# A change to a kernel

A Trainium2 kernel in Tile for eight cores. Each change is traced through the code before it is run; then its result is given, and at the end why.

## The inputs

From the reference program:

~~~python
D_MODEL = 1024
BATCH = 1
SEQ = 2048
DEPTH = 1
D_INNER = 2 * D_MODEL
GLA_WIDTH = D_INNER // 2
MLSTM_WIDTH = D_INNER - GLA_WIDTH
GLA_HEADS = 4
GLA_KEY_WIDTH = GLA_WIDTH // 2
GLA_DK = GLA_KEY_WIDTH // GLA_HEADS
GLA_DV = GLA_WIDTH // GLA_HEADS
GLA_GATE_RANK = 16
GLA_GATE_TAU = 16.0
MLSTM_HEADS = 4
MLSTM_DH = MLSTM_WIDTH // MLSTM_HEADS
QKV_BLOCK = 4
QKV_NBLOCKS = MLSTM_WIDTH // QKV_BLOCK
CONV_WIDTH = 4
CHUNK = 64
EPS = 1e-6
SPLIT_SIZES = (GLA_KEY_WIDTH, GLA_KEY_WIDTH, GLA_WIDTH, GLA_WIDTH, GLA_GATE_RANK, MLSTM_WIDTH, MLSTM_WIDTH)
PROJ_WIDTH = sum(SPLIT_SIZES)
kernel_name = "hymba_style_gla_mlstm_hybrid"
_first_inputs = setup_float32
_narrow_inputs = setup_float32
~~~

The reference program's inputs, by name, type and shape, before any split over the cores:

~~~text
x: bfloat16 [1, 2048, 1024]
norm_g: bfloat16 [1024]
w_in: bfloat16 [1024, 5136]
w_gla_gate_up: bfloat16 [16, 512]
b_gla_gate: bfloat16 [512]
gla_norm_g: bfloat16 [4, 256]
conv_w: bfloat16 [4, 1024]
conv_b: bfloat16 [1024]
w_q_m: bfloat16 [256, 4, 4]
w_k_m: bfloat16 [256, 4, 4]
w_v_m: bfloat16 [256, 4, 4]
w_igate: bfloat16 [3072, 4]
b_igate: bfloat16 [4]
w_fgate: bfloat16 [3072, 4]
b_fgate: bfloat16 [4]
mlstm_norm_g: bfloat16 [4, 256]
mlstm_skip: bfloat16 [1024]
w_out: bfloat16 [2048, 1024]
final_norm_g: bfloat16 [1024]
~~~

## The kernel

This version passes the check below. Parts that the changes do not touch are left out, as marked.

~~~python
import contextlib
import numpy as np
import concourse.bass as bass
import concourse.tile as tile
from concourse import mybir
from concourse.libnrt import (
    PhysicalAddress,
    get_dma_mask_from_physical,
    logical_to_physical_core_id,
)
BF = mybir.dt.bfloat16
F32 = mybir.dt.float32
I32 = mybir.dt.int32
ACT = mybir.ActivationFunctionType
OP = mybir.AluOpType
POOL = mybir.EngineType.Pool
GROUPS = [list(range(8))]
T = 1024
NT = 8
EPS = 1e-6
def input_shard_spec():
    return {}
def _const_tables():
    j = np.arange(128)[:, None]
    i = np.arange(128)[None, :]
    ident = (j == i).astype(np.float32)
    tri = (j <= i).astype(np.float32)
    pbias = np.where(j <= i, 0.0, 1e30).astype(np.float32)
    blk = (j // 4 == i // 4).astype(np.float32)
    ones = np.ones((128, 128), np.float32)
    cmask = np.full((128, 16), -1e30, np.float32)
    for m in range(16):
        cmask[m, :m] = 0.0
    cmask[16:, :] = 0.0
    sel7 = np.zeros((128, 128), np.float32)
    sel7[7, :] = 1.0
    common = np.concatenate([ident, tri, pbias, blk, ones, cmask, sel7], axis=1)
    half = np.zeros((2, 128, 9), np.float32)
    for f in range(2):
        half[f, :, 0] = f
        for c in range(8):
            half[f, f * 8 + c, 1 + c] = 1.0
    return common, half.reshape(256, 9)
def kernel(tc: tile.TileContext, ins: dict, outs: list) -> None:
    nc = tc.nc
    x, w_in, w_out = ins["x"][0], ins["w_in"], ins["w_out"]
    out = outs[0][0]
    common_np, half_np = _const_tables()
    common_d = nc.inline_tensor(common_np, name="ctab")
    half_d = nc.inline_tensor(half_np, name="htab")
    pid = nc.partition_id()
    h = pid // 2
    hf = pid % 2
    v, s, g, pe, sy = nc.vector, nc.scalar, nc.gpsimd, nc.tensor, nc.sync
    st = contextlib.ExitStack()
    with st:
        P = st.enter_context(tc.sbuf_pool(name="persist", bufs=1))
        W = st.enter_context(tc.sbuf_pool(name="work", bufs=2))
        J = st.enter_context(tc.sbuf_pool(name="junkp", bufs=2))
        F4 = st.enter_context(tc.sbuf_pool(name="f4", bufs=4))
        T2 = st.enter_context(tc.sbuf_pool(name="t2", bufs=6))
        W4 = st.enter_context(tc.sbuf_pool(name="w4", bufs=5))
        PA = st.enter_context(tc.psum_pool(name="pa", bufs=4))
        PB = st.enter_context(tc.psum_pool(name="pb", bufs=2))
        def bank(dt=F32):
            return PA.tile([128, 512 if dt == F32 else 1024], dt, tag="bank", name="bank")
        def two():
            return PB.tile([128, 2, 512], F32, tag="two", name="two")
        grecv = P.tile([128, 8, 16], F32, name="grecv")
        recvS = P.tile([128, 770], BF, name="recvS")
        orecv = [P.tile([128, 2, 8, 64], BF, name=f"orecv{r}") for r in range(4)]
        xall = P.tile([128, 8, 1024], BF, name="xall")
        uT = P.tile([128, 8, T], BF, name="uT")
        yrecv = [xall, uT]
        cc = st.enter_context(
            tc.collective(
                replica_groups=GROUPS,
                shared_outs=[grecv[:], recvS[:]] + [o[:] for o in orecv] + [xall[:], uT[:]],
                sems=8,
            )
        )
        xv = x[bass.ds(hf * 1024, 1024), :].rearrange("(t p) d -> p t d", p=128)
        sy.dma_start(out=xall[:, 0:1, :], in_=xv[:, 0:1, :])
        sy.dma_start(out=xall[:, 1:2, :], in_=xv[:, 1:2, :])
        sy.dma_start(out=xall[:, 2:4, :], in_=xv[:, 2:4, :])
        ident = P.tile([128, 128], F32, name="ident")
        s.dma_start(out=ident[:], in_=common_d[:, 0:128])
        vecb = P.tile([128, 25], BF, name="vecb")
        s.dma_start(out=vecb[:, 0:8], in_=ins["norm_g"][:].rearrange("(t p) -> p t", p=128))
        halo = J.tile([3, 1024], BF, tag="junk", name="halo")
        s.dma_start(out=halo[:], in_=x[bass.ds(hf * 1021, 3), :])
        htab = P.tile([128, 9], F32, name="htab_s")
        s.dma_start(out=htab[:], in_=half_d[bass.ds(hf * 128, 128), :])
        def wload(name, off, n):
            wt = (W4.tile([128, 8, n], BF, tag="w4", name=name) if n == 256
                  else T2.tile([128, 8, n], BF, tag="t2", name=name))
            sy.dma_start(out=wt[:], in_=w_in[:, bass.ds(off, n)].rearrange("(k p) n -> p k n", p=128))
            return wt
        wxm = wload("wxm", 3088 + h * 256, 256)
        sy.dma_start(out=xall[:, 4:6, :], in_=xv[:, 4:6, :])
        sy.dma_start(out=xall[:, 6:8, :], in_=xv[:, 6:8, :])
        for t in range(2):
            g.dma_start(out=vecb[:, 8 + t * 4 : 12 + t * 4],
                        in_=ins["conv_w"][:, bass.ds(h * 256 + t * 128, 128)].rearrange("k p -> p k"))
        for off, n, src in [
            (16, 2, ins["conv_b"][bass.ds(h * 256, 256)].rearrange("(t p) -> p t", p=128)),
            (18, 2, ins["mlstm_skip"][bass.ds(h * 256, 256)].rearrange("(t p) -> p t", p=128)),
            (20, 2, ins["mlstm_norm_g"][bass.ds(h, 1), :].rearrange("a (t p) -> p (a t)", p=128)),
            (22, 2, ins["gla_norm_g"][bass.ds(h, 1), :].rearrange("a (t p) -> p (a t)", p=128)),
            (24, 1, ins["b_gla_gate"][bass.ds(h * 128, 128)].rearrange("(t p) -> p t", p=128)),
        ]:
            g.dma_start(out=vecb[:, off : off + n], in_=src)
        bd4 = P.tile([128, 6, 4], BF, name="bd4")
        for q, nm in enumerate(("w_q_m", "w_k_m", "w_v_m")):
            g.dma_start(
                out=bd4[:, q * 2 : q * 2 + 2, :],
                in_=ins[nm][bass.ds(h * 64, 64), :, :]
                .rearrange("n d e -> (n d) e")
                .rearrange("(t p) e -> p t e", p=128),
            )
        ctab = P.tile([128, common_np.shape[1] - 128], F32, name="ctab_s")
        s.dma_start(out=ctab[:], in_=common_d[:, 128:])
        wg4 = P.tile([128, 2, 3, 2, 4], BF, name="wg4")
        for gi, nm in enumerate(("w_igate", "w_fgate")):
            for q in range(3):
                g.dma_start(
                    out=wg4[:, gi, q, :, :],
                    in_=ins[nm][bass.ds(q * 1024 + h * 256, 256), :].rearrange("(t p) e -> p t e", p=128),
                )
        bg = P.tile([128, 2], BF, name="bg")
        for gi, nm in enumerate(("b_igate", "b_fgate")):
            g.dma_start(out=bg[:, gi : gi + 1], in_=ins[nm][bass.ds(h, 1)].partition_broadcast(128))
        wup = P.tile([16, 128], BF, name="wup")
        g.dma_start(out=wup[:], in_=ins["w_gla_gate_up"][:, bass.ds(h * 128, 128)])
        wvr = W4.tile([128, 8, 272], BF, tag="w4", name="wvr")
        sy.dma_start(out=wvr[:, :, 256:272], in_=w_in[:, 3072:3088].rearrange("(k p) n -> p k n", p=128))
        sy.dma_start(out=wvr[:, :, 0:256],
                     in_=w_in[:, bass.ds(1024 + h * 256, 256)].rearrange("(k p) n -> p k n", p=128))
        wk = wload("wk", 512 + h * 128, 128)
        wzg = wload("wzg", 2048 + h * 256, 256)
        wzm = wload("wzm", 4112 + h * 256, 256)
        wq = wload("wq", h * 128, 128)
        wouts = P.tile([128, 16, 1024], BF, name="wouts")
        fg = P.tile([128, 1024], BF, name="fg")
        sy.dma_start(out=fg[:], in_=ins["final_norm_g"][:].partition_broadcast(128))
        for q in range(4):
            sy.dma_start(out=wouts[:, q * 4 : q * 4 + 4, :],
                         in_=w_out[q * 512 : (q + 1) * 512, :].rearrange("(k p) n -> p k n", p=128))
        trif = ctab[:, 0:128]
        pbias = ctab[:, 128:256]
        blkf = ctab[:, 256:384]
        onesf = ctab[:, 384:512]
        cmask = ctab[0:16, 512:528]
        sel7 = ctab[0:16, 528:656]
        idf = ident[:]
        flag = htab[:, 0:1]
        idb = P.tile([128, 128], BF, name="idb")
        v.tensor_copy(out=idb[:], in_=idf)
        trii = trif.bitcast(I32)
        epsb = P.tile([128, 1], F32, name="epsb")
        v.memset(epsb[:], EPS)
        oneb = P.tile([128, 1], F32, name="oneb")
        v.memset(oneb[:], 1.0)
        vec = P.tile([128, 25], F32, name="vec")
        v.tensor_copy(out=vec[:, 0:8], in_=vecb[:, 0:8])
        g.tensor_copy(out=vec[:, 8:25], in_=vecb[:, 8:25])
        ssq = P.tile([128, 9], F32, name="ssq")
        rstd = P.tile([128, 9], F32, name="rstd")
        hT = P.tile([128, 8, 3], BF, name="hT")
        def rms_stats(dst, src, n, t):
            junk = J.tile([128, 1024], BF, tag="junk", name="junk")
            if t % 2 == 0:
                s.activation(junk[0:n, :], src, ACT.Square, accum_out=dst)
            else:
                v.scalar_tensor_tensor(out=junk[0:n, :], in0=src, scalar=1.0, in1=src,
                                       op0=OP.mult, op1=OP.mult, accum_out=dst)
        def rstd_of(dst, src, inv_n, n=128):
            i = s.activation(dst, src, ACT.Sqrt, bias=epsb[0:n, :], scale=inv_n)
            v.reciprocal(out=dst, in_=dst)
            return i
        def transposes(t0):
            for t in (t0, t0 + 1):
                rms_stats(ssq[:, t : t + 1], xall[:, t, :], 128, t)
            last = rstd_of(rstd[:, t0 : t0 + 2], ssq[:, t0 : t0 + 2], 1.0 / 1024)
            for t in (t0, t0 + 1):
                eng = v if t % 2 == 0 else g
                eng.tensor_scalar(out=xall[:, t, :], in0=xall[:, t, :], scalar1=rstd[:, t : t + 1],
                                  scalar2=None, op0=OP.mult)
            for kk in range(2):
                bk = bank(BF)
                for k2 in range(4):
                    for t in range(2):
                        pe.transpose(bk[:, k2 * 256 + t * 128 : k2 * 256 + (t + 1) * 128],
                                     xall[:, t0 + t, (kk * 4 + k2) * 128 : (kk * 4 + k2 + 1) * 128], idb[:])
                for k2 in range(4):
                    k = kk * 4 + k2
                    dst = uT[:, k, t0 * 128 : t0 * 128 + 256]
                    src = bk[:, k2 * 256 : (k2 + 1) * 256]
                    if k2 % 2 == 0:
                        s.activation(dst, src, ACT.Copy, scale=vec[:, k : k + 1])
                    else:
                        v.tensor_scalar(out=dst, in0=src, scalar1=vec[:, k : k + 1], scalar2=None, op0=OP.mult)
            return last
        xmT = P.tile([128, 2, 3 + T], BF, name="xmT")
        cT = P.tile([128, 2, T], BF, name="cT")
        def xm_stage(n):
            for t in range(2):
                bk = bank()
                for k in range(8):
                    pe.matmul(bk[:], wxm[:, k, t * 128 : (t + 1) * 128], uT[:, k, n * 512 : (n + 1) * 512],
                              start=(k == 0), stop=(k == 7))
                v.tensor_copy(out=xmT[:, t, 3 + n * 512 : 3 + (n + 1) * 512], in_=bk[:])
        transposes(0)
        transposes(2)
        hn = J.tile([3, 1024], BF, tag="junk", name="hn")
        rms_stats(ssq[0:3, 8:9], halo[:], 3, 0)
        rstd_of(rstd[0:3, 8:9], ssq[0:3, 8:9], 1.0 / 1024, 3)
        v.tensor_scalar(out=hn[:], in0=halo[:], scalar1=rstd[0:3, 8:9], scalar2=flag[0:3, :],
                        op0=OP.mult, op1=OP.mult)
        hb = bank(BF)
        for k in range(8):
            pe.transpose(hb[:, k * 4 : k * 4 + 3], hn[:, k * 128 : (k + 1) * 128], idb[0:3, 0:3])
        v.tensor_tensor(out=hT[:], in0=hb[:, 0:32].rearrange("p (k c) -> p k c", c=4)[:, :, 0:3],
                        in1=vec[:, 0:8].unsqueeze(2).to_broadcast([128, 8, 3]), op=OP.mult)
        xm_stage(0)
        hps = bank()
        for t in range(2):
            for k in range(8):
                pe.matmul(hps[:, t * 4 : t * 4 + 3], wxm[:, k, t * 128 : (t + 1) * 128], hT[:, k, :],
                          start=(k == 0), stop=(k == 7))
        v.tensor_copy(out=xmT[:, :, 0:3], in_=hps[:, 0:8].rearrange("p (t c) -> p t c", c=4)[:, :, 0:3])
# ... lines 232 to 234 left out
        dg = P.tile([128, 2, 4, 128], BF, name="dg")
        for t in range(2):
            for k in range(4):
                g.tensor_scalar(out=dg[:, t, k, :], in0=idb[:], scalar1=vec[:, 8 + t * 4 + k : 9 + t * 4 + k],
                                scalar2=None, op0=OP.mult)
        bd = P.tile([128, 6, 128], BF, name="bd")
        for q in range(6):
            g.tensor_tensor(
                out=bd[:, q, :].rearrange("p (n e) -> p n e", e=4),
                in0=blkf.rearrange("p (n e) -> p n e", e=4),
                in1=bd4[:, q, :].unsqueeze(1).to_broadcast([128, 32, 4]), op=OP.mult)
        bdt_ps = bank(BF)
        for q in range(6):
            pe.transpose(bdt_ps[:, q * 128 : (q + 1) * 128], bd[:, q, :], idb[:])
        bdt = J.tile([128, 1024], BF, tag="junk", name="bdt")
        v.tensor_copy(out=bdt[:, 0:768], in_=bdt_ps[:, 0:768])
        def bdq(q):
            return bdt[:, q * 128 : (q + 1) * 128]
        wg_ps = bank()
        for t in range(2):
            pe.matmul(wg_ps[:, t * 8 : t * 8 + 8], bdq(t), wg4[:, :, 0, t, :], start=True, stop=False)
            pe.matmul(wg_ps[:, t * 8 : t * 8 + 8], bdq(2 + t), wg4[:, :, 1, t, :], start=False, stop=True)
            pe.matmul(wg_ps[:, 16 + t * 8 : 24 + t * 8], bdq(4 + t), wg4[:, :, 2, t, :], start=True, stop=True)
        for t in range(2):
            pe.matmul(wg_ps[:, 128 + t * 128 : 256 + t * 128], bdq(2 + t), bdq(t), start=True, stop=True)
        wgc = P.tile([128, 32], BF, name="wgc")
        v.tensor_copy(out=wgc[:], in_=wg_ps[:, 0:32])
        kq = P.tile([128, 2, 128], BF, name="kq")
        v.tensor_scalar(out=kq[:].rearrange("p t c -> p (t c)"), in0=wg_ps[:, 128:384], scalar1=1.0 / 16,
                        scalar2=None, op0=OP.mult)
        with tc.issue_after(last_sqrt.ins):
            for n in range(2):
                for t in range(2):
                    bk = bank()
                    for k in range(4):
                        pe.matmul(bk[:], dg[:, t, k, :], xmT[:, t, n * 512 + k : n * 512 + k + 512],
                                  start=(k == 0), stop=(k == 3))
                    s.activation(cT[:, t, n * 512 : (n + 1) * 512], bk[:], ACT.Silu, bias=vec[:, 16 + t : 17 + t])
        gps = bank()
        for c in range(NT):
            gsl = gps[:, c * 8 : c * 8 + 8]
            for t in range(2):
                pe.matmul(gsl, cT[:, t, c * 128 : (c + 1) * 128], wgc[:, t * 8 : t * 8 + 8], start=(t == 0), stop=False)
            for t in range(2):
                pe.matmul(gsl, xmT[:, t, 3 + c * 128 : 3 + (c + 1) * 128], wgc[:, 16 + t * 8 : 24 + t * 8],
                          start=False, stop=(t == 1))
        gpart = P.tile([128, 4, 2, 8, 2], F32, name="gpart")
        for a in range(2):
            v.tensor_copy(out=gpart[:, :, a, :, :],
                          in_=gps[:, 0:64].rearrange("p (c q e) -> p e c q", c=8, q=2))
        inc = cc.remote_dma_broadcast_einops(
            grecv[:], gpart[:].rearrange("p e a c q -> p (e a c q)"), remote_sem=cc.sems[0],
            rearrange="R p (S q) -> S p R q", sizes={"q": 16})
        cc.wait_inc(cc.sems[0], inc, acquire=[grecv[:]])
        vg = P.tile([128, NT, 256], BF, name="vg")
        rtok = P.tile([128, NT, 16], BF, name="rtok")
        for t in range(NT):
            bk = bank()
            for k in range(8):
                pe.matmul(bk[:, 0:272], uT[:, k, t * 128 : (t + 1) * 128], wvr[:, k, :],
                          start=(k == 0), stop=(k == 7))
            v.tensor_copy(out=rtok[:, t, :], in_=bk[:, 256:272])
# ... lines 297 to 300 left out
        rT = T2.tile([16, T], BF, tag="t2", name="rT")
        v.tensor_copy(out=rT[:], in_=rps[0:16, :])
        gsum = P.tile([128, 2, 8, 2], F32, name="gsum")
# ... lines 304 to 306 left out
        ia = P.tile([128, 16], F32, name="ia")
        zf = P.tile([128, 16], F32, name="zf")
# ... lines 309 to 311 left out
        nab = F4.tile([128, T + 16], F32, tag="f4", name="nab")
        zmn = F4.tile([128, T], F32, tag="f4", name="zmn")
        Sp = F4.tile([128, T], F32, tag="f4", name="Sp")
# ... lines 315 to 323 left out
        lf = P.tile([128, 16], F32, name="lf")
# ... lines 325 to 330 left out
        rf = P.tile([128, 9], F32, name="rf")
        v.tensor_copy(out=rf[:, 0:8], in_=Sp3[:, :, 63])
        v.tensor_copy(out=rf[:, 8:9], in_=Sp[:, T - 1 : T])
        df = F4.tile([128, T], F32, tag="f4", name="df")
        v.tensor_tensor(out=df[:].rearrange("p (c t) -> p c t", t=128), in0=Sp3,
                        in1=rf[:, 0:8].unsqueeze(2).to_broadcast([128, 8, 128]), op=OP.subtract)
        ke = T2.tile([128, T], BF, tag="t2", name="ke")
        s.activation(ke[:], df[:], ACT.Exp, scale=1.0 / 16)
        eg2 = P.tile([128, 16], F32, name="eg2")
# ... lines 340 to 344 left out
        qe = T2.tile([128, T], BF, tag="t2", name="qe")
        def proj(wt, col, dstfn):
            tw = two()
            for n in range(2):
                for k in range(8):
                    pe.matmul(tw[:, n, :], wt[:, k, col : col + 128], uT[:, k, n * 512 : (n + 1) * 512],
                              start=(k == 0), stop=(k == 7))
            dstfn(tw[:].rearrange("p n t -> p (n t)"))
        kg = P.tile([128, T], BF, name="kg")
        proj(wk, 0, lambda ps: v.tensor_tensor(out=kg[:], in0=ps, in1=ke[:], op=OP.mult))
        ktk = T2.tile([128, T], BF, tag="t2", name="ktk")
# ... lines 356 to 359 left out
        Q = P.tile([128, 2, 256], F32, name="Q")
        Rb = P.tile([128, 8, 256], BF, name="Rb")
        sendS = P.tile([128, 770], BF, name="sendS")
# ... lines 363 to 372 left out
        tot = P.tile([128, 16], F32, name="tot")
        v.tensor_copy(out=tot[:], in_=bps[:, 16:32])
        inc_ = P.tile([128, 16], F32, name="inc_")
        zero16 = P.tile([128, 16], F32, name="zero16")
        v.memset(zero16[:], 0.0)
        v.tensor_tensor_scan(out=inc_[:], data0=tot[:], data1=zero16[:], initial=0.0, op0=OP.add, op1=OP.add)
        Bt = P.tile([128, 16], F32, name="Bt")
        v.tensor_tensor(out=inc_[:], in0=inc_[:], in1=tot[:], op=OP.subtract)
        v.tensor_tensor(out=Bt[:], in0=bps[:, 0:16], in1=inc_[:], op=OP.add)
        gt = P.tile([128, 16], F32, name="gt")
# ... lines 383 to 385 left out
        cm = P.tile([16, 128], F32, name="cm")
        gT = P.tile([16, 128], F32, name="gT")
        v.tensor_copy(out=gT[:], in_=gtp[0:16, 0:128])
        v.tensor_tensor_scan(out=cm[:], data0=gT[:], data1=gT[:], initial=-1e30, op0=OP.max, op1=OP.max)
        dgm = P.tile([16, 16], F32, name="dgm")
# ... lines 391 to 393 left out
        off = P.tile([16, 16], F32, name="off")
        v.tensor_tensor(out=off[:], in0=cps[0:16, 0:16], in1=cmask, op=OP.add)
        om = P.tile([16, 1], F32, name="om")
        v.tensor_reduce(out=om[:], in_=off[:], axis=mybir.AxisListType.X, op=OP.max)
        Mx = P.tile([16, 128], F32, name="Mx")
# ... lines 399 to 402 left out
        mt = P.tile([128, 16], F32, name="mt")
        v.tensor_tensor(out=mt[:], in0=Bt[:], in1=mtp[:, 0:16], op=OP.add)
        Mp = P.tile([128, 9], F32, name="Mp")
# ... lines 406 to 412 left out
        def own(name, src):
            d = P.tile([128, 8], F32, name=name + "d")
            o = P.tile([128, 8], F32, name=name)
            v.tensor_tensor(out=d[:], in0=src[:, 8:16], in1=src[:, 0:8], op=OP.subtract)
            v.scalar_tensor_tensor(out=o[:], in0=d[:], scalar=flag, in1=src[:, 0:8], op0=OP.mult, op1=OP.add)
            return o
        gow = own("gow", gt)
        mow = own("mow", mt)
        mex = P.tile([128, 4, 8], F32, name="mex")
# ... lines 422 to 431 left out
        vm = P.tile([128, NT, 257], BF, name="vm")
        g.memset(vm[:, :, 256:257], 1.0)
        for t2 in range(4):
# ... lines 435 to 441 left out
        C = P.tile([128, 2, 2, 257], F32, name="C")
        Cb = P.tile([128, 8, 2, 257], BF, name="Cb")
        for c in range(8):
            bk = bank()
            for d in range(2):
                pe.matmul(bk[:, d * 128 : (d + 1) * 128], cT[:, d, c * 128 : (c + 1) * 128], kq[:, d, :],
                          start=True, stop=True)
            km = W.tile([128, 256], BF, tag="km", name="km")
            s.activation(km[:], bk[:, 0:256], ACT.Copy, scale=wkx[:, c : c + 1])
            for d in range(2):
                bk = bank()
                pe.matmul(bk[:, 0:257], km[:, d * 128 : (d + 1) * 128], vm[:, c, :], start=True, stop=True)
                nx = (c + 1) % 2
                if c == 0:
                    s.copy(C[:, nx, d, :], bk[:, 0:257])
                else:
                    dst = C[:, nx, d, :] if c < 7 else sendS[:, 256 + d * 257 : 256 + (d + 1) * 257]
                    v.scalar_tensor_tensor(out=dst, in0=C[:, c % 2, d, :], scalar=dec[:, c : c + 1],
                                           in1=bk[:, 0:257], op0=OP.mult, op1=OP.add)
                if c < 7:
                    g.tensor_copy(out=Cb[:, c + 1, d, :], in_=C[:, nx, d, :])
        rs = cc.sems[1]
        for arm in tc.SwitchCoreId([POOL], n=512):
            ph = logical_to_physical_core_id((arm.logical ^ 1) % 128, arm.node_id_4, trn_type="TRN2")
            pa = PhysicalAddress.from_phys(ph)
            cc.remote_dma(recvS[:], sendS[:], remote_sem=rs, pid=pa.pnc, routing_id=arm.pa.rid,
                          dma_engine_mask=0xFFFF)
        cc.wait_inc(rs, 16, acquire=[recvS[:]])
        last_exp = s.activation(qe[:], df[:], ACT.Exp, scale=-1.0 / 16)
        qg = P.tile([128, T], BF, name="qg")
        proj(wq, 0, lambda ps: v.scalar_tensor_tensor(
            out=qg[:], in0=ps, scalar=128.0 ** -0.5, in1=qe[:], op0=OP.mult, op1=OP.mult))
        wi = F4.tile([128, 8, 128], F32, tag="f4", name="wi")
        v.tensor_tensor(out=wi[:], in0=mb3, in1=Mp[:, 0:8].unsqueeze(2).to_broadcast([128, 8, 128]), op=OP.subtract)
        E = F4.tile([128, 8, 128], F32, tag="f4", name="E")
        for c in range(8):
            v.scalar_tensor_tensor(out=E[:, c, :], in0=mb3[:, c, :], scalar=gow[:, c : c + 1], in1=pbias,
                                   op0=OP.subtract, op1=OP.max)
        wib = T2.tile([128, T], BF, tag="t2", name="wib")
        s.activation(wib[:], wi[:].rearrange("p c t -> p (c t)"), ACT.Exp, scale=-1.0)
        Eb = P.tile([128, 8, 128], BF, name="Eb")
        last_exp = s.activation(Eb[:], E[:], ACT.Exp, scale=-1.0)
        qw = W4.tile([128, 2, T], BF, tag="w4", name="qw")
        for c in range(2):
            v.tensor_tensor(out=qw[:, c, :], in0=cT[:, c, :], in1=wib[:], op=OP.mult)
        szT = P.tile([128, 4, T], BF, name="szT")
        for c in range(4):
            proj(wzg if c < 2 else wzm, (c % 2) * 128, lambda ps: s.copy(szT[:, c, :], ps))
        with tc.issue_after(last_exp.ins):
            for c in range(4):
                s.activation(szT[:, c, :], szT[:, c, :], ACT.Silu)
        kmT = W4.tile([128, 2, T], BF, tag="w4", name="kmT")
        for d in range(2):
            tw = two()
            for n in range(2):
                pe.matmul(tw[:, n, :], kq[:, d, :], cT[:, d, n * 512 : (n + 1) * 512], start=True, stop=True)
            s.copy(kmT[:, d, :], tw[:].rearrange("p n t -> p (n t)"))
        xres = W4.tile([128, 2, 1024], BF, tag="w4", name="xres")
        for r in range(2):
            for a in range(2):
                sy.dma_start(out=xres[a * 64 : (a + 1) * 64, r, :],
                             in_=x[bass.ds(pid * 64 + (a * 1024 + r * 512), 64), :])
        sc = W4.tile([128, 2, T], BF, tag="w4", name="sc")
        for c in range(2):
            g.tensor_scalar(out=sc[:, c, :], in0=cT[:, c, :], scalar1=vec[:, 18 + c : 19 + c], scalar2=None, op0=OP.mult)
        stg = P.tile([128, 8, 128], BF, name="stg")
        g.memset(stg[:], 0.0)
        ini = P.tile([128, 770], BF, name="ini")
        v.tensor_scalar(out=ini[:], in0=recvS[:], scalar1=flag, scalar2=None, op0=OP.mult)
        for c in range(8):
            if c == 0:
                g.tensor_scalar(out=Rb[:, 0, :], in0=ini[:, 0:256], scalar1=injg[:, 0:1], scalar2=None, op0=OP.mult)
            else:
                tg = W.tile([128, 256], BF, tag="tg", name="tg")
                g.tensor_scalar(out=tg[:], in0=ini[:, 0:256], scalar1=injg[:, c : c + 1], scalar2=None, op0=OP.mult)
                g.tensor_tensor(out=Rb[:, c, :], in0=Rb[:, c, :], in1=tg[:], op=OP.add)
        for c in range(8):
# ... lines 519 to 521 left out
            else:
                tm = W.tile([128, 514], BF, tag="tm", name="tm")
                s.activation(tm[:], ini[:, 256:770], ACT.Copy, scale=injm[:, c : c + 1])
                v.tensor_tensor(out=cb, in0=cb, in1=tm[:], op=OP.add)
        oT = [T2.tile([128, 2, 512], BF, tag="t2", name=f"oT{r}") for r in range(4)]
        yout = [None, None]
        def cs(c):
            return slice(c * 128, (c + 1) * 128)
        def gla_pair(pr):
            c0 = pr * 2
            sp = bank()
            for i in range(2):
                pe.matmul(sp[:, i * 128 : (i + 1) * 128], kg[:, cs(c0 + i)], qg[:, cs(c0 + i)], start=True, stop=True)
            v.copy_predicated(out=stg[:, c0 : c0 + 2, :], mask=trii.unsqueeze(1).to_broadcast([128, 2, 128]),
                              data=sp[:, 0:256].rearrange("p (c t) -> p c t", c=2))
            og = bank()
            ss = W.tile([128, 2], F32, tag="ssg", name="ssg")
            on = W.tile([128, 2, 256], BF, tag="on", name="on")
            for i in range(2):
# ... lines 541 to 543 left out
                j1 = W.tile([128, 256], BF, tag="j1", name="j1")
# ... lines 545 to 557 left out
        def mlstm_pair(pr):
# ... lines 559 to 564 left out
            sm = W.tile([128, 2, 128], BF, tag="sm", name="sm")
# ... lines 566 to 568 left out
            ss = W.tile([128, 2], F32, tag="ssm", name="ssm")
            dn = W.tile([128, 2], F32, tag="dn", name="dn")
            on = W.tile([128, 2, 256], BF, tag="on", name="on")
            for i in range(2):
# ... lines 573 to 576 left out
                j1 = W.tile([128, 256], BF, tag="j1", name="j1")
# ... lines 578 to 592 left out
            tmp = W.tile([128, 2, 256], BF, tag="tmp", name="tmp")
# ... lines 594 to 597 left out
            v.tensor_tensor(out=oT[2 + r][:, :, o2 : o2 + 256], in0=tmp[:], in1=szT[:, 2:4, tsl], op=OP.mult)
        def exchange(q):
            rs = cc.sems[2 + q]
            inc = cc.remote_dma_broadcast_einops(
                orecv[q][:], oT[q][:], remote_sem=rs, rearrange="R p c (S t) -> S p c R t", sizes={"t": 64})
            cc.wait_inc(rs, inc, acquire=[orecv[q][:]])
        def outmm(q, acc):
            for n in range(2):
                for hh in range(4):
                    for c in range(2):
                        row = (q // 2) * 8 + hh * 2 + c
                        pe.matmul(acc[:, n, :], orecv[q][:, c, 2 * hh : 2 * hh + 2, :].rearrange("p a t -> p (a t)"),
                                  wouts[:, row, n * 512 : (n + 1) * 512],
                                  start=(hh == 0 and c == 0), stop=(hh == 3 and c == 1))
        yacc = [None, None]
        def outproj_gla(r):
            acc = two()
            outmm(r, acc)
            yacc[r] = F4.tile([128, 1024], F32, tag="f4", name=f"yacc{r}")
            for n in range(2):
                v.tensor_tensor(out=yacc[r][:, n * 512 : (n + 1) * 512], in0=acc[:, n, :],
                                in1=xres[:, r, n * 512 : (n + 1) * 512], op=OP.add)
        def outproj_mlstm(r):
            acc = two()
            outmm(2 + r, acc)
            y = F4.tile([128, 1024], F32, tag="f4", name="y")
            yo = T2.tile([128, 1024], BF, tag="t2", name=f"yout{r}")
            ys = W.tile([128, 4], F32, tag="ys", name="ys")
            for n in range(2):
                sl = slice(n * 512, (n + 1) * 512)
                v.tensor_tensor(out=y[:, sl], in0=acc[:, n, :], in1=yacc[r][:, sl], op=OP.add)
                jj = W.tile([128, 512], BF, tag="jj", name="jj")
# ... lines 630 to 633 left out
            s.activation(yo[:, 0:512], yacc[r][:, 0:512], ACT.Copy, scale=ys[:, 3:4])
            v.tensor_scalar(out=yo[:, 512:1024], in0=yacc[r][:, 512:1024], scalar1=ys[:, 3:4], scalar2=None, op0=OP.mult)
            yout[r] = yo
        def gather(r):
            yo = yout[r]
            rs = cc.sems[6 + r]
            base = out[r * 512 : r * 512 + 1, :]
            for a in range(2):
                row = a * 1024 + r * 512
                sy.dma_start(out=out[row : row + 64, :], in_=yo[a * 64 : (a + 1) * 64, :])
            for arm in tc.SwitchCoreId([POOL], n=512):
                rk = arm.logical % 8
                b0 = arm.logical - rk
                phs = [logical_to_physical_core_id((b0 + i) % 128, arm.node_id_4, trn_type="TRN2") for i in range(8)]
                masks = [get_dma_mask_from_physical(phs[i], phs[0]) for i in range(8)]
                if rk == 0:
                    cc.wait_inc(rs, sum(bin(m).count("1") for m in masks[1:]), acquire=[yrecv[r][:]])
                else:
                    pa = PhysicalAddress.from_phys(phs[0])
                    for R in (rk,):
                        cc.remote_dma(yrecv[r][:, R, :], yo[:], remote_sem=rs, pid=pa.pnc,
                                      routing_id=arm.pa.rid, dma_engine_mask=masks[rk])
            for a in range(2):
                row = a * 1024 + r * 512
                sy.dma_start(
                    out=out[row + 64 : row + 512, :].rearrange("(c t) d -> t c d", t=64),
                    in_=yrecv[r][a * 64 : (a + 1) * 64, 1:8, :])
        for pr in range(4):
            gla_pair(pr)
# ... lines 663 to 677 left out
~~~

## The check

Each version is built for the chip and then run in the instruction-level simulator with its race detector on. The run must end, and the outputs must be finite and agree with the reference within bounds. A version can fail by a data race, a semaphore race, a deadlock, NaN or inf, wrong values, a read of memory that it has not written, or a refusal by the build. The simulator fills memory that was never written with NaN and refuses most reads of bytes that still belong to an earlier tile. Tile gives a tile its slot at its first write; tiles of one tag take their slots in the order in which the code first writes them, while other ready work may be reordered; a deadlock over slots is found when the kernel is built.

## Change 1, to the kernel above

~~~diff
--- before.py
+++ after.py
@@ -34,7 +34,7 @@
     cmask[16:, :] = 0.0
     sel7 = np.zeros((128, 128), np.float32)
     sel7[7, :] = 1.0
-    common = np.concatenate([ident, tri, pbias, blk, ones, cmask, sel7], axis=1)
+    common = np.concatenate([ident, blk, tri, pbias, ones, cmask, sel7], axis=1)
     half = np.zeros((2, 128, 9), np.float32)
     for f in range(2):
         half[f, :, 0] = f
@@ -56,10 +56,10 @@
     with st:
         P = st.enter_context(tc.sbuf_pool(name="persist", bufs=1))
         W = st.enter_context(tc.sbuf_pool(name="work", bufs=2))
-        J = st.enter_context(tc.sbuf_pool(name="junkp", bufs=2))
+        J = st.enter_context(tc.sbuf_pool(name="junkp", bufs=1))
         F4 = st.enter_context(tc.sbuf_pool(name="f4", bufs=4))
         T2 = st.enter_context(tc.sbuf_pool(name="t2", bufs=6))
-        W4 = st.enter_context(tc.sbuf_pool(name="w4", bufs=5))
+        X4 = st.enter_context(tc.sbuf_pool(name="x4", bufs=4))
         PA = st.enter_context(tc.psum_pool(name="pa", bufs=4))
         PB = st.enter_context(tc.psum_pool(name="pb", bufs=2))
         def bank(dt=F32):
@@ -69,47 +69,41 @@
         grecv = P.tile([128, 8, 16], F32, name="grecv")
         recvS = P.tile([128, 770], BF, name="recvS")
         orecv = [P.tile([128, 2, 8, 64], BF, name=f"orecv{r}") for r in range(4)]
-        xall = P.tile([128, 8, 1024], BF, name="xall")
+        xp = [X4.tile([128, 2, 1024], BF, tag="x4", name=f"x{i}") for i in range(4)]
         uT = P.tile([128, 8, T], BF, name="uT")
-        yrecv = [xall, uT]
+        wbuf = P.tile([128, 8192], BF, name="wbuf")
+        yrecv = [wbuf[:].rearrange("p (r d) -> p r d", r=8), uT[:]]
         cc = st.enter_context(
             tc.collective(
                 replica_groups=GROUPS,
-                shared_outs=[grecv[:], recvS[:]] + [o[:] for o in orecv] + [xall[:], uT[:]],
+                shared_outs=[grecv[:], recvS[:]] + [o[:] for o in orecv] + [wbuf[:], uT[:]],
                 sems=8,
             )
         )
         xv = x[bass.ds(hf * 1024, 1024), :].rearrange("(t p) d -> p t d", p=128)
-        sy.dma_start(out=xall[:, 0:1, :], in_=xv[:, 0:1, :])
-        sy.dma_start(out=xall[:, 1:2, :], in_=xv[:, 1:2, :])
-        sy.dma_start(out=xall[:, 2:4, :], in_=xv[:, 2:4, :])
-        ident = P.tile([128, 128], F32, name="ident")
-        s.dma_start(out=ident[:], in_=common_d[:, 0:128])
+        sy.dma_start(out=xp[0][:, 0:1, :], in_=xv[:, 0:1, :])
+        sy.dma_start(out=xp[0][:, 1:2, :], in_=xv[:, 1:2, :])
+        sy.dma_start(out=xp[1][:], in_=xv[:, 2:4, :])
+        ident = P.tile([128, 256], F32, name="ident")
+        s.dma_start(out=ident[:], in_=common_d[:, 0:256])
         vecb = P.tile([128, 25], BF, name="vecb")
         s.dma_start(out=vecb[:, 0:8], in_=ins["norm_g"][:].rearrange("(t p) -> p t", p=128))
-        halo = J.tile([3, 1024], BF, tag="junk", name="halo")
+        halo = T2.tile([3, 1024], BF, tag="t2", name="halo")
         s.dma_start(out=halo[:], in_=x[bass.ds(hf * 1021, 3), :])
         htab = P.tile([128, 9], F32, name="htab_s")
         s.dma_start(out=htab[:], in_=half_d[bass.ds(hf * 128, 128), :])
-        def wload(name, off, n):
-            wt = (W4.tile([128, 8, n], BF, tag="w4", name=name) if n == 256
-                  else T2.tile([128, 8, n], BF, tag="t2", name=name))
-            sy.dma_start(out=wt[:], in_=w_in[:, bass.ds(off, n)].rearrange("(k p) n -> p k n", p=128))
-            return wt
-        wxm = wload("wxm", 3088 + h * 256, 256)
-        sy.dma_start(out=xall[:, 4:6, :], in_=xv[:, 4:6, :])
-        sy.dma_start(out=xall[:, 6:8, :], in_=xv[:, 6:8, :])
+        def wload(wt, off, n):
+            sy.dma_start(out=wt, in_=w_in[:, bass.ds(off, n)].rearrange("(k p) n -> p k n", p=128))
+        wxm = P.tile([128, 8, 256], BF, name="wxm")
+        wload(wxm[:], 3088 + h * 256, 256)
+        sy.dma_start(out=xp[2][:], in_=xv[:, 4:6, :])
+        sy.dma_start(out=xp[3][:], in_=xv[:, 6:8, :])
+        ctab = P.tile([128, common_np.shape[1] - 256], F32, name="ctab_s")
+        sy.dma_start(out=ctab[:], in_=common_d[:, 256:])
         for t in range(2):
-            g.dma_start(out=vecb[:, 8 + t * 4 : 12 + t * 4],
+            s.dma_start(out=vecb[:, 8 + t * 4 : 12 + t * 4],
                         in_=ins["conv_w"][:, bass.ds(h * 256 + t * 128, 128)].rearrange("k p -> p k"))
-        for off, n, src in [
-            (16, 2, ins["conv_b"][bass.ds(h * 256, 256)].rearrange("(t p) -> p t", p=128)),
-            (18, 2, ins["mlstm_skip"][bass.ds(h * 256, 256)].rearrange("(t p) -> p t", p=128)),
-            (20, 2, ins["mlstm_norm_g"][bass.ds(h, 1), :].rearrange("a (t p) -> p (a t)", p=128)),
-            (22, 2, ins["gla_norm_g"][bass.ds(h, 1), :].rearrange("a (t p) -> p (a t)", p=128)),
-            (24, 1, ins["b_gla_gate"][bass.ds(h * 128, 128)].rearrange("(t p) -> p t", p=128)),
-        ]:
-            g.dma_start(out=vecb[:, off : off + n], in_=src)
+        s.dma_start(out=vecb[:, 16:18], in_=ins["conv_b"][bass.ds(h * 256, 256)].rearrange("(t p) -> p t", p=128))
         bd4 = P.tile([128, 6, 4], BF, name="bd4")
         for q, nm in enumerate(("w_q_m", "w_k_m", "w_v_m")):
             g.dma_start(
@@ -118,28 +112,36 @@
                 .rearrange("n d e -> (n d) e")
                 .rearrange("(t p) e -> p t e", p=128),
             )
-        ctab = P.tile([128, common_np.shape[1] - 128], F32, name="ctab_s")
-        s.dma_start(out=ctab[:], in_=common_d[:, 128:])
-        wg4 = P.tile([128, 2, 3, 2, 4], BF, name="wg4")
+        wg4 = P.tile([128, 2, 2, 3, 4], BF, name="wg4")
         for gi, nm in enumerate(("w_igate", "w_fgate")):
-            for q in range(3):
+            for t in range(2):
                 g.dma_start(
-                    out=wg4[:, gi, q, :, :],
-                    in_=ins[nm][bass.ds(q * 1024 + h * 256, 256), :].rearrange("(t p) e -> p t e", p=128),
+                    out=wg4[:, gi, t, :, :],
+                    in_=ins[nm][:, :].rearrange("(q c) e -> c q e", q=3)[bass.ds(h * 256 + t * 128, 128), :, :],
                 )
+        for off, n, src in [
+            (24, 1, ins["b_gla_gate"][bass.ds(h * 128, 128)].rearrange("(t p) -> p t", p=128)),
+            (18, 2, ins["mlstm_skip"][bass.ds(h * 256, 256)].rearrange("(t p) -> p t", p=128)),
+            (20, 2, ins["mlstm_norm_g"][bass.ds(h, 1), :].rearrange("a (t p) -> p (a t)", p=128)),
+            (22, 2, ins["gla_norm_g"][bass.ds(h, 1), :].rearrange("a (t p) -> p (a t)", p=128)),
+        ]:
+            g.dma_start(out=vecb[:, off : off + n], in_=src)
         bg = P.tile([128, 2], BF, name="bg")
         for gi, nm in enumerate(("b_igate", "b_fgate")):
             g.dma_start(out=bg[:, gi : gi + 1], in_=ins[nm][bass.ds(h, 1)].partition_broadcast(128))
         wup = P.tile([16, 128], BF, name="wup")
         g.dma_start(out=wup[:], in_=ins["w_gla_gate_up"][:, bass.ds(h * 128, 128)])
-        wvr = W4.tile([128, 8, 272], BF, tag="w4", name="wvr")
-        sy.dma_start(out=wvr[:, :, 256:272], in_=w_in[:, 3072:3088].rearrange("(k p) n -> p k n", p=128))
-        sy.dma_start(out=wvr[:, :, 0:256],
-                     in_=w_in[:, bass.ds(1024 + h * 256, 256)].rearrange("(k p) n -> p k n", p=128))
-        wk = wload("wk", 512 + h * 128, 128)
-        wzg = wload("wzg", 2048 + h * 256, 256)
-        wzm = wload("wzm", 4112 + h * 256, 256)
-        wq = wload("wq", h * 128, 128)
+        wvr = wbuf[:, 0:2176].rearrange("p (k n) -> p k n", k=8)
+        wk = wbuf[:, 2176:3200].rearrange("p (k n) -> p k n", k=8)
+        wzg = wbuf[:, 3200:5248].rearrange("p (k n) -> p k n", k=8)
+        wzm = wbuf[:, 5248:7296].rearrange("p (k n) -> p k n", k=8)
+        wq = T2.tile([128, 8, 128], BF, tag="t2", name="wq")
+        wload(wvr[:, :, 256:272], 3072, 16)
+        wload(wvr[:, :, 0:256], 1024 + h * 256, 256)
+        wload(wk, 512 + h * 128, 128)
+        wload(wzg, 2048 + h * 256, 256)
+        wload(wzm, 4112 + h * 256, 256)
+        wload(wq[:], h * 128, 128)
         wouts = P.tile([128, 16, 1024], BF, name="wouts")
         fg = P.tile([128, 1024], BF, name="fg")
         sy.dma_start(out=fg[:], in_=ins["final_norm_g"][:].partition_broadcast(128))
@@ -148,11 +150,11 @@
                          in_=w_out[q * 512 : (q + 1) * 512, :].rearrange("(k p) n -> p k n", p=128))
         trif = ctab[:, 0:128]
         pbias = ctab[:, 128:256]
-        blkf = ctab[:, 256:384]
-        onesf = ctab[:, 384:512]
-        cmask = ctab[0:16, 512:528]
-        sel7 = ctab[0:16, 528:656]
-        idf = ident[:]
+        onesf = ctab[:, 256:384]
+        cmask = ctab[0:16, 384:400]
+        sel7 = ctab[0:16, 400:528]
+        idf = ident[:, 0:128]
+        blkf = ident[:, 128:256]
         flag = htab[:, 0:1]
         idb = P.tile([128, 128], BF, name="idb")
         v.tensor_copy(out=idb[:], in_=idf)
@@ -161,14 +163,17 @@
         v.memset(epsb[:], EPS)
         oneb = P.tile([128, 1], F32, name="oneb")
         v.memset(oneb[:], 1.0)
+        warm = P.tile([128, 1], F32, name="warm")
+        s.activation(warm[:], oneb[:], ACT.Sqrt)
         vec = P.tile([128, 25], F32, name="vec")
         v.tensor_copy(out=vec[:, 0:8], in_=vecb[:, 0:8])
-        g.tensor_copy(out=vec[:, 8:25], in_=vecb[:, 8:25])
+        v.tensor_copy(out=vec[:, 8:18], in_=vecb[:, 8:18])
+        g.tensor_copy(out=vec[:, 18:25], in_=vecb[:, 18:25])
         ssq = P.tile([128, 9], F32, name="ssq")
         rstd = P.tile([128, 9], F32, name="rstd")
         hT = P.tile([128, 8, 3], BF, name="hT")
         def rms_stats(dst, src, n, t):
-            junk = J.tile([128, 1024], BF, tag="junk", name="junk")
+            junk = J.tile([128, 1024], BF, tag=f"junk{t % 2}", name="junk")
             if t % 2 == 0:
                 s.activation(junk[0:n, :], src, ACT.Square, accum_out=dst)
             else:
@@ -180,18 +185,17 @@
             return i
         def transposes(t0):
             for t in (t0, t0 + 1):
-                rms_stats(ssq[:, t : t + 1], xall[:, t, :], 128, t)
+                rms_stats(ssq[:, t : t + 1], xp[t // 2][:, t % 2, :], 128, t)
             last = rstd_of(rstd[:, t0 : t0 + 2], ssq[:, t0 : t0 + 2], 1.0 / 1024)
             for t in (t0, t0 + 1):
-                eng = v if t % 2 == 0 else g
-                eng.tensor_scalar(out=xall[:, t, :], in0=xall[:, t, :], scalar1=rstd[:, t : t + 1],
-                                  scalar2=None, op0=OP.mult)
+                v.tensor_scalar(out=xp[t // 2][:, t % 2, :], in0=xp[t // 2][:, t % 2, :], scalar1=rstd[:, t : t + 1],
+                                scalar2=None, op0=OP.mult)
             for kk in range(2):
                 bk = bank(BF)
                 for k2 in range(4):
                     for t in range(2):
                         pe.transpose(bk[:, k2 * 256 + t * 128 : k2 * 256 + (t + 1) * 128],
-                                     xall[:, t0 + t, (kk * 4 + k2) * 128 : (kk * 4 + k2 + 1) * 128], idb[:])
+                                     xp[t0 // 2][:, t, (kk * 4 + k2) * 128 : (kk * 4 + k2 + 1) * 128], idb[:])
                 for k2 in range(4):
                     k = kk * 4 + k2
                     dst = uT[:, k, t0 * 128 : t0 * 128 + 256]
@@ -212,7 +216,7 @@
                 v.tensor_copy(out=xmT[:, t, 3 + n * 512 : 3 + (n + 1) * 512], in_=bk[:])
         transposes(0)
         transposes(2)
-        hn = J.tile([3, 1024], BF, tag="junk", name="hn")
+        hn = T2.tile([3, 1024], BF, tag="t2", name="hn")
         rms_stats(ssq[0:3, 8:9], halo[:], 3, 0)
         rstd_of(rstd[0:3, 8:9], ssq[0:3, 8:9], 1.0 / 1024, 3)
         v.tensor_scalar(out=hn[:], in0=halo[:], scalar1=rstd[0:3, 8:9], scalar2=flag[0:3, :],
@@ -235,26 +239,26 @@
         dg = P.tile([128, 2, 4, 128], BF, name="dg")
         for t in range(2):
             for k in range(4):
-                g.tensor_scalar(out=dg[:, t, k, :], in0=idb[:], scalar1=vec[:, 8 + t * 4 + k : 9 + t * 4 + k],
+                v.tensor_scalar(out=dg[:, t, k, :], in0=idb[:], scalar1=vec[:, 8 + t * 4 + k : 9 + t * 4 + k],
                                 scalar2=None, op0=OP.mult)
         bd = P.tile([128, 6, 128], BF, name="bd")
         for q in range(6):
-            g.tensor_tensor(
+            (v if q in (4, 5) else g).tensor_tensor(
                 out=bd[:, q, :].rearrange("p (n e) -> p n e", e=4),
                 in0=blkf.rearrange("p (n e) -> p n e", e=4),
                 in1=bd4[:, q, :].unsqueeze(1).to_broadcast([128, 32, 4]), op=OP.mult)
         bdt_ps = bank(BF)
         for q in range(6):
             pe.transpose(bdt_ps[:, q * 128 : (q + 1) * 128], bd[:, q, :], idb[:])
-        bdt = J.tile([128, 1024], BF, tag="junk", name="bdt")
+        bdt = T2.tile([128, 1024], BF, tag="t2", name="bdt")
         v.tensor_copy(out=bdt[:, 0:768], in_=bdt_ps[:, 0:768])
         def bdq(q):
             return bdt[:, q * 128 : (q + 1) * 128]
         wg_ps = bank()
         for t in range(2):
-            pe.matmul(wg_ps[:, t * 8 : t * 8 + 8], bdq(t), wg4[:, :, 0, t, :], start=True, stop=False)
-            pe.matmul(wg_ps[:, t * 8 : t * 8 + 8], bdq(2 + t), wg4[:, :, 1, t, :], start=False, stop=True)
-            pe.matmul(wg_ps[:, 16 + t * 8 : 24 + t * 8], bdq(4 + t), wg4[:, :, 2, t, :], start=True, stop=True)
+            pe.matmul(wg_ps[:, t * 8 : t * 8 + 8], bdq(t), wg4[:, :, t, 0, :], start=True, stop=False)
+            pe.matmul(wg_ps[:, t * 8 : t * 8 + 8], bdq(2 + t), wg4[:, :, t, 1, :], start=False, stop=True)
+            pe.matmul(wg_ps[:, 16 + t * 8 : 24 + t * 8], bdq(4 + t), wg4[:, :, t, 2, :], start=True, stop=True)
         for t in range(2):
             pe.matmul(wg_ps[:, 128 + t * 128 : 256 + t * 128], bdq(2 + t), bdq(t), start=True, stop=True)
         wgc = P.tile([128, 32], BF, name="wgc")
@@ -481,7 +485,7 @@
         s.activation(wib[:], wi[:].rearrange("p c t -> p (c t)"), ACT.Exp, scale=-1.0)
         Eb = P.tile([128, 8, 128], BF, name="Eb")
         last_exp = s.activation(Eb[:], E[:], ACT.Exp, scale=-1.0)
-        qw = W4.tile([128, 2, T], BF, tag="w4", name="qw")
+        qw = X4.tile([128, 2, T], BF, tag="x4", name="qw")
         for c in range(2):
             v.tensor_tensor(out=qw[:, c, :], in0=cT[:, c, :], in1=wib[:], op=OP.mult)
         szT = P.tile([128, 4, T], BF, name="szT")
@@ -490,18 +494,18 @@
         with tc.issue_after(last_exp.ins):
             for c in range(4):
                 s.activation(szT[:, c, :], szT[:, c, :], ACT.Silu)
-        kmT = W4.tile([128, 2, T], BF, tag="w4", name="kmT")
+        kmT = X4.tile([128, 2, T], BF, tag="x4", name="kmT")
         for d in range(2):
             tw = two()
             for n in range(2):
                 pe.matmul(tw[:, n, :], kq[:, d, :], cT[:, d, n * 512 : (n + 1) * 512], start=True, stop=True)
             s.copy(kmT[:, d, :], tw[:].rearrange("p n t -> p (n t)"))
-        xres = W4.tile([128, 2, 1024], BF, tag="w4", name="xres")
+        xres = X4.tile([128, 2, 1024], BF, tag="x4", name="xres")
         for r in range(2):
             for a in range(2):
                 sy.dma_start(out=xres[a * 64 : (a + 1) * 64, r, :],
                              in_=x[bass.ds(pid * 64 + (a * 1024 + r * 512), 64), :])
-        sc = W4.tile([128, 2, T], BF, tag="w4", name="sc")
+        sc = X4.tile([128, 2, T], BF, tag="x4", name="sc")
         for c in range(2):
             g.tensor_scalar(out=sc[:, c, :], in0=cT[:, c, :], scalar1=vec[:, 18 + c : 19 + c], scalar2=None, op0=OP.mult)
         stg = P.tile([128, 8, 128], BF, name="stg")
@@ -647,7 +651,7 @@
                 phs = [logical_to_physical_core_id((b0 + i) % 128, arm.node_id_4, trn_type="TRN2") for i in range(8)]
                 masks = [get_dma_mask_from_physical(phs[i], phs[0]) for i in range(8)]
                 if rk == 0:
-                    cc.wait_inc(rs, sum(bin(m).count("1") for m in masks[1:]), acquire=[yrecv[r][:]])
+                    cc.wait_inc(rs, sum(bin(m).count("1") for m in masks[1:]), acquire=[yrecv[r]])
                 else:
                     pa = PhysicalAddress.from_phys(phs[0])
                     for R in (rk,):
~~~

### Trace

1. Hunks in diff order.
- `common` order becomes ident, blk, tri, pbias, ones, cmask, sel7.
- `J` goes from bufs 2 to 1. `W4` (5) is replaced by `X4` (4).
- `xall` becomes `xp[0..3]` in tag x4. New `wbuf` [128, 8192] BF replaces `xall` in `shared_outs` and as `yrecv[0]`.
- `ident` widens to 256 columns. `halo`, `hn` and `bdt` move to tag t2. `wxm` goes to `P`.
- `ctab` comes from column 256 over the sync queue. `conv_w` and `conv_b` loads go to the scalar queue.
- `wg4` becomes [128, 2, 2, 3, 4] with new DMA views. The other `vecb` loads come later.
- `wvr`, `wk`, `wzg`, `wzm` are slices of `wbuf`. `wq` is a t2 tile.
- `warm` is added. The `vec` copy is split at 18. Junk tags become `junk0` and `junk1`.
- The rstd scaling, `dg`, and `bd` for q 4 and 5 move to VectorE.
- `qw`, `kmT`, `xres`, `sc` use tag x4. `acquire` takes `yrecv[r]` without `[:]`.

2. Tables. The widths are 128·5 + 16 + 128 = 784. From column 256, 528 remain: tri 0:128, pbias 128:256, ones 256:384, cmask 384:400, sel7 400:528. These match the new slices. `ident[:, 128:256]` holds blk, as `blkf` says. Closed.

3. `vec`. Columns 0:8 come from `norm_g`. Columns 8:16 come from two `conv_w` loads of four, and 16:18 from `conv_b`; `v.tensor_copy(out=vec[:, 8:18]...)` reads just these. The Pool copy reads 18:25, filled by 18:20, 20:22, 22:24 and 24. Every column has a writer.

4. `wg4`. The source has 3·1024 rows; `"(q c) e -> c q e"` sliced at h·256 + t·128 gives [128, 3, 4], with element (p, q, e) at row q·1024 + h·256 + t·128 + p. The old form placed that row at `[p, gi, q, t, e]`; the new one places it at `[p, gi, t, q, e]`. The matmuls read `wg4[:, :, t, 0, :]`, `t, 1` and `t, 2`, each [128, 2, 4]. The values are the same.

5. Moved ops. `bd` for q 4 and 5 on VectorE has both SBUF inputs starting at partition 0, so the different-quadrant hang in the Trainium skill's VectorE page does not arise. `dg` reads `idb` and a pointer scalar, also at partition 0. `warm` reads `oneb` after `v.memset(oneb[:], 1.0)`, and sqrt of 1 is finite.

6. `transposes`. For t0 = 0: `xp[0][:, 0, :]` and `xp[0][:, 1, :]`. For t0 = 6: `xp[3]`, 0 and 1. The loads fill xp[0] in two halves and xp[1..3] whole from tiles 2:4, 4:6, 6:8. The calls for t0 = 4 and 6 would lie in lines 232 to 234, which are left out.

7. Tag x4. Writes 1 to 4 are x0..x3. `qw` is the fifth and needs x0's last transpose finished; that transpose waits for nothing from `qw`. `kmT`, `xres`, `sc` take the other three. The four last until `mlstm_pair` and the output stage, and no later x4 tile is printed. No cycle.

8. Tag t2, six slots. First writes: halo, wq, hn, bdt, rT, ke, ktk, qe, wib, oT0..3, yout0, yout1. ktk needs a slot: halo is dead after `hn`. Could qe wait for wq while wq's matmuls wait for qe? In `proj(wq, 0, ...)` the matmuls read only `wq` and `uT`; only the evacuation reads `qe`. Even strict rotation lets them finish first. The four oT and two yout need six slots, with wib, qe and older tiles dead. No deadlock.

9. Junk. `junk0` is written by ScalarE only and `junk1` by VectorE only, one slot each; the halo statistics use t = 0. No reader exists. Reuse costs waiting only.

10. Space per partition. W4 frees 5·4352 = 21760 and xall 16384. Added are X4 16384, wbuf 16384 and wxm 4096. J stays 4096, and ident plus ctab cancel (+512, −512). The net is about −1280 bytes, plus the small `warm`. It fits.

11. Slices of `wbuf`. 8·272 = 2176, +1024 = 3200, +2048 = 5248, +2048 = 7296. There is no overlap, and each slice is loaded before its matmuls. Columns 7296:8192 receive no load.

12. Can a peer's `remote_dma` into core 0's `wbuf` land while core 0 still reads weights? The peer's gather(0) sends a yout built in `outproj_mlstm(0)`, whose `outmm(2 + r, acc)` needs core 0's exchange(2). That `oT[2]` is written with `in1=szT[:, 2:4, tsl]`, after both wzm projections. `yacc[0]` needs exchange(0), hence core 0's `oT[0]`, though the lines that write it are partly left out. `kg` needs `ke`, which comes through the gate chain from `rT`; all eight wvr groups feed `rtok`. The overlap seems to be ordered by data, as for `uT` in gather(1).

13. Who reads `wbuf` as `yrecv[0]`? The last loop of `gather` is outside the switch arms: `in_=yrecv[r][a * 64 : (a + 1) * 64, 1:8, :]`. All eight cores run it. On core 0, seven peers fill R = 1..7 first, each with 1024 columns, so flat 1024:8192 is written and 7296:8192 is included.

14. On cores 1 to 7 nobody sends to them. `cc.remote_dma(yrecv[r][:, R, :], yo[:]...)` targets `phs[0]`. The local view R = 7 is flat 7168:8192. wzm wrote 7168:7296; the remaining 896 columns on all 128 partitions have no writer. Before the change this DMA read `xall`, whose eight row tiles had all been loaded, so there the discarded copy read defined data. `uT` for r = 1 is also full.

15. Is that read closed by anything? `acquire=[yrecv[r]]` sits in the rk == 0 arm and writes no bytes on other cores. `wbuf` sits in the bufs=1 pool and has no `memset`. `shared_outs` as printed shows no fill. So in gather(0) the DMA on cores 1 to 7 reads 896 never-written columns, NaN in the simulator, and stores them to `out` on those cores. Those cores' `out` did not hold right values before either, so it is evidently not compared. What remains uncertain is whether a discarded copy of unwritten bytes is objected to.

16. The `acquire` operand is now an access pattern already, for both `yrecv` entries, so dropping `[:]` changes nothing.

17. Weighing. Tables, weights, slots, space and cross-core order hold on the printed lines. The one fault is certain on every schedule: an unwritten read of `wbuf[:, 7296:8192]` through `yrecv[0]` on seven cores. The check lists a read of unwritten memory as a failure. NaN on the way is the other name for the same event. The forecast is a failure by that read, with real room for a pass if only core 0's data counts.

Verdict before the run: it reads memory that it has not written, or goes out of bounds (chance of passing: 42 in 100).

### Result

The version read memory that it had not written, or went out of bounds.

~~~text
concourse.bass_interp.WorkerFailure: Worker process crashed during simulation: 2 (exit code 1), 3 (exit code 1), 4 (exit code 1), 5 (exit code 1), 7 (exit code 1)
Worker 2 raised RuntimeError: Attempt to read data for sbuf tensor wbuf_136 (id: 17) accessed memory that's partially uninitialized
(The other workers' errors are in this exception's `raised`, and on stderr.)
~~~

## Trying a fix

Step 14 found it, and step 15 named the read: `wbuf_136` is partially uninitialized in columns 7296:8192, reported for worker 2, while workers 2, 3, 4, 5 and 7 crashed and core 0 did not. The tail needs a local writer on every core; a memset leaves the layout and every send unchanged.

~~~diff
--- before.py
+++ after.py
@@ -162,4 +162,5 @@
         epsb = P.tile([128, 1], F32, name="epsb")
         v.memset(epsb[:], EPS)
+        v.memset(wbuf[:, 7296:8192], 0.0)
         oneb = P.tile([128, 1], F32, name="oneb")
         v.memset(oneb[:], 1.0)
~~~

The four weight slices fill 0:7296 and the memset fills the rest, so the view's rows 1:8 are defined on all cores. No space is added. The new risk is on core 0, where row 7 arrives from a peer over the zeroed bytes; the early VectorE write precedes the later VectorE write of `oT[2]`, whose exchange every sender needs. A second fault hidden behind the crash is the larger risk. Chance of passing: 86 in 100.

The patched version passed the check.

The run confirms that the unwritten tail was what stopped the check; it was not run on a chip. The patch only quiets the check: cores 1 to 7 still copy weights, now followed by zeros, into their own `out`. It gives up nothing of the change. "on every core" is false: core 0 gets the tail from a peer. The message names only the tile; the columns 7296:8192 come from the code. That core 0 is not listed proves little, since cores 5 and 7 are also unlisted.

## Why change 1 failed

The rule is the simulator's: a DMA copy's read of SBUF bytes that nothing has written is refused, even if the copied result is discarded. It applies on cores 1 to 7 because the last loop of `gather` runs there too, while every send goes to core 0. `cc.wait_inc` in the `rk == 0` arm only declares a count. The join pads the other arms up to it, so the read after it goes ahead there with no row received. Before the change, `xall` was fully loaded with x. A chip would likely only copy leftover bytes into discarded rows.

The trace in hindsight. The forecast was right, and by the real cause: steps 13 to 15 found it. Step 15 is false in "and stores them to `out` on those cores": the simulator raised RuntimeError at the read, before any store. Step 17 errs likewise in calling NaN "the other name for the same event": the read was refused, and no NaN travelled on. The seven cores of the trace follow from the code; the message does not show 5 and 7. The result settles step 15's doubt: a discarded copy of unwritten bytes is refused. The pass of the patched version supports steps 2, 4, 7, 8 and 10 and bears out that the rows copied on cores 1 to 7 are not compared. Step 6 for t0 = 4 and 6, and step 12 for the gate chain and `oT[0]`, rested on left-out lines.

To carry over. When a receive buffer is moved onto SBUF memory that was only partly loaded, check every DMA read that all cores run, outside the rank arms, on the cores that receive nothing: each byte that such a read covers needs a local writer there, even if the result is discarded, or the read must be kept off those cores.
